# A change to a kernel

A Trainium2 kernel in Tile for eight cores. Each change is traced through the code before it is run; then its result is given, and at the end why.

## The inputs

From the reference program:

~~~python
D_MODEL = 2048
BATCH = 1
SEQ = 256
DEPTH = 1
GRID_W = 64
CTX_LEN = 256
HEAD_DIM = 128
MIX_WIDTH = D_MODEL
ATT_HEADS = MIX_WIDTH // 2 // HEAD_DIM
KV_HEADS = ATT_HEADS // 4
GROUP = ATT_HEADS // KV_HEADS
M_HEADS = (MIX_WIDTH - ATT_HEADS * HEAD_DIM) // HEAD_DIM
ATT_Q_W = ATT_HEADS * HEAD_DIM
KV_W = KV_HEADS * HEAD_DIM
M_W = M_HEADS * HEAD_DIM
N_GATES = 4 * M_HEADS
PROJ_WIDTH = ATT_Q_W + 2 * KV_W + 4 * M_W + N_GATES
SPLIT_POINTS = (ATT_Q_W, ATT_Q_W + KV_W, ATT_Q_W + 2 * KV_W, ATT_Q_W + 2 * KV_W + 2 * M_W,
                ATT_Q_W + 2 * KV_W + 3 * M_W, ATT_Q_W + 2 * KV_W + 4 * M_W)
AXIS_DIM = HEAD_DIM // 2
ROPE_THETA = 10000.0
Q_BLOCK = 128
MLSTM_CHUNK = 64
CONV_K = 5
D_FF = 256 * ((8 * D_MODEL // 3 + 255) // 256)
N_MOD = 9
RMS_EPS = 1e-6
kernel_name = 'hybrid_gqa_mlstm_macaron_dit_layer'
_drawn_inputs = setup_float32
def setup_float32(seed: int = 0) -> dict:
    key = jax.random.key(0)
    ks = jax.random.split(key, 20)
    D = D_MODEL
    nrm = lambda k, shape, scale: jax.random.normal(k, shape, jnp.float32) * scale
    f_bias = jnp.linspace(3.0, 6.0, M_HEADS, dtype=jnp.float32)
    gate_sel = jnp.array([0.0, 1.0, 0.0, 1.0], jnp.float32)
    gate_b = (nrm(ks[16], (DEPTH, 4, M_HEADS), 0.1)
              + gate_sel[None, :, None] * f_bias[None, None, :]).reshape(DEPTH, N_GATES)
    return {
        'x': nrm(ks[0], (BATCH, SEQ, D), 1.0),
        'c': nrm(ks[1], (BATCH, D), 1.0),
        'ctx': nrm(ks[2], (BATCH, CTX_LEN, D), 1.0),
        'c_ctx': nrm(ks[3], (D,), 1.0),
        'w_mod': nrm(ks[4], (DEPTH, D, N_MOD * D), 0.5 * D ** -0.5),
        'b_mod': nrm(ks[5], (DEPTH, N_MOD * D), 0.02),
        'g_norm': 1.0 + nrm(ks[6], (DEPTH, 3, D), 0.02),
        'w_ffn1_up': nrm(ks[7], (DEPTH, D, 2 * D_FF), D ** -0.5),
        'w_ffn1_down': nrm(ks[8], (DEPTH, D_FF, D), D_FF ** -0.5),
        'w_ffn2_up': nrm(ks[9], (DEPTH, D, 2 * D_FF), D ** -0.5),
        'w_ffn2_down': nrm(ks[10], (DEPTH, D_FF, D), D_FF ** -0.5),
        'w_in': nrm(ks[11], (DEPTH, D, PROJ_WIDTH), D ** -0.5),
        'q_gain': 1.0 + nrm(ks[12], (DEPTH, HEAD_DIM), 0.02),
        'k_gain': 1.0 + nrm(ks[13], (DEPTH, HEAD_DIM), 0.02),
        'conv_w': nrm(ks[14], (DEPTH, CONV_K, 2 * M_W), CONV_K ** -0.5),
        'conv_b': nrm(ks[15], (DEPTH, 2 * M_W), 0.02),
        'gate_b': gate_b,
        'm_gain': 1.0 + nrm(ks[17], (DEPTH, M_W), 0.02),
        'w_out': nrm(ks[18], (DEPTH, MIX_WIDTH, D), MIX_WIDTH ** -0.5),
        'g_final': 1.0 + nrm(ks[19], (D,), 0.02),
    }
def setup_float32(seed=0):
    import zlib
    import numpy as np
    out = dict(_drawn_inputs(seed))
    spreads = {}
    factors = {'b_mod': 3.204,
     'g_norm': 8.0,
     'q_gain': 8.0,
     'k_gain': 8.0,
     'conv_b': 64.0,
     'm_gain': 64.0,
     'g_final': 8.395,
     'conv_w': 4.446}
    for name, (base, spread) in spreads.items():
        noise = np.random.default_rng([zlib.crc32(name.encode()), seed]).standard_normal(out[name].shape)
        drawn = base * np.exp(spread * noise) if base else spread * noise
        out[name] = __import__('jax').numpy.asarray(drawn.astype(out[name].dtype))
    for name, factor in factors.items():
        out[name] = (out[name] * factor).astype(out[name].dtype)
    return out
def setup_inputs():
    return {k: jnp.asarray(v).astype(jnp.bfloat16) for k, v in setup_float32(0).items()}
~~~

## The kernel

This version passes the check below. Parts that the changes do not touch are left out, as marked.

~~~python
import math
import numpy as np
import ml_dtypes
import concourse.bass as bass
from concourse import mybir
F32 = mybir.dt.float32
BF = mybir.dt.bfloat16
ALU = mybir.AluOpType
ACT = mybir.ActivationFunctionType
AX = mybir.AxisListType
GROUPS = [list(range(8))]
D = 2048
KT = 16
# ... lines 14 to 16 left out
LNSC = -0.5 * math.log(128.0)
# ... lines 18 to 49 left out
def kernel(tc, ins, outs):
# ... lines 51 to 58 left out
    with es:
        cp = es.enter_context(tc.sbuf_pool(name="const", bufs=1))
        wp = es.enter_context(tc.sbuf_pool(name="weights", bufs=1))
        xp = es.enter_context(tc.sbuf_pool(name="acts", bufs=1))
        sp = es.enter_context(tc.sbuf_pool(name="scratch", bufs=2))
        ps = es.enter_context(tc.psum_pool(name="ps", bufs=8))
        def bank(shape, dt=F32, name="bank"):
            return ps.tile(shape, dt, name=name, tag="b")
        def after(ins, earlier):
            tc.add_manual_dep(ins.ins, earlier.ins.name, mybir.DependencyInfo(mybir.DependencyClass.Sync, mybir.DependencyReason.DATA), reason="load pacing")
        held = []
# ... lines 70 to 76 left out
        def woven(t, src):
            paced(t, src)
            for _ in range(3):
# ... lines 80 to 88 left out
        def t8(shape, name):
            return xp.tile(shape, BF, name=name, tag="a8", bufs=4)
        ident = cp.tile([128, 128], BF, name="ident")
        load(ident[:], tabs["ident_b"][:, :])
# ... lines 93 to 107 left out
        def load_wmod(ms, slot, ld=load):
# ... lines 109 to 114 left out
        def load_wu(name, i, qs, t=None, ld=load, slot=0):
            w = ins[name][0].rearrange("(k p) (h c) -> p h k c", p=128, h=2)
            o, n = PIECES[i]
            if t is None:
# ... lines 119 to 139 left out
        lnsc = cp.tile([128, 1], F32, name="lnsc")
        nc.gpsimd.memset(lnsc[:], LNSC)
        gcols = cp.tile([128, 2, 128], F32, name="gcols")
        nc.gpsimd.memset(gcols[:], 0.0)
        def rsqrt_cols(dst, ssq, n, tag):
            p, f = dst.shape[0], dst.shape[1]
            ms = sp.tile([128, 2], F32, name="ms_" + tag, tag="ms")
            nc.vector.tensor_scalar(ms[0:p, 0:f], ssq, 1.0 / n, EPS, op0=ALU.mult, op1=ALU.add)
            nc.gpsimd.tensor_tensor(dst, ms[0:p, 0:f], nhalf[0:p, 0:f], op=ALU.pow)
        def rsqrt_act(dst, ssq, n, tag):
            p = dst.shape[0]
            nc.scalar.activation(dst, ssq, ACT.Ln, scale=1.0 / n, bias=epsc[0:p])
            nc.scalar.activation(dst, dst, ACT.Exp, scale=-0.5)
# ... lines 153 to 155 left out
        def evac(dst, src):
            evac_flip[0] ^= 1
            if evac_flip[0]:
                nc.scalar.activation(dst, src, ACT.Copy)
            else:
                nc.vector.tensor_copy(dst, src)
        E_ = mybir.EngineType
        region = [None]
        def fixed_order(*more):
            if region[0] is not None:
                region[0].close()
            region[0] = ExitStack()
            region[0].enter_context(tc.manual_schedule(engines={E_.PE, E_.Activation, E_.SP, E_.Pool, *more}))
        fixed_order()
# ... lines 170 to 174 left out
        pbm = bank([128, 64], BF, "pbm")
        bmT = cp.tile([128, 2, 9], F32, name="bmT")
        for j in range(2):
            nc.tensor.transpose(pbm[:, j * 16:j * 16 + 9], bm[:, j * 128:(j + 1) * 128], ident[0:9, 0:9])
        nc.vector.tensor_copy(bmT[:], pbm[:, 0:32].rearrange("p (j m) -> p j m", j=2)[:, :, 0:9])
        pgn = bank([128, 64], BF, "pgn")
        nc.tensor.transpose(pgn[:, 0:48], gn[:], ident[0:48, 0:48])
        gT = cp.tile([128, 3, 8, 2], F32, name="gT")
        nc.vector.tensor_copy(gT[:].rearrange("p i r j -> p (i r j)"), pgn[:, 0:48])
        def mods_matmul(wts, n, tag):
            pm = bank([128, n, 2, 2, 2], F32, "pm" + tag)
            def run(ms):
                for _ in one_by_one(ms):
# ... lines 188 to 195 left out
        def mods_gather(pm, n, m0, tag):
            mine = cp.tile([128, n, 2, 2], F32, name="mine" + tag)
            for mi in range(n):
                nc.vector.tensor_tensor(mine[:, mi], pm[:, mi, :, 0],
                                        bmT[:, :, m0 + mi].unsqueeze(2).to_broadcast([128, 2, 2]), op=ALU.add)
            nc.vector.tensor_tensor(mine[:], mine[:], pm[:, :, :, 1], op=ALU.add)
# ... lines 202 to 206 left out
        def mods(wts, m0, tag):
            pm, run, _ = mods_matmul(wts, len(wts), tag)
            run(range(len(wts)))
            return mods_gather(pm, len(wts), m0, tag)
        last_gain = [None]
        def gains_of(ev, ms, mg, i, vs, tag):
            res = {}
            for v in vs:
                G = cp.tile([128, 8, 2], F32, name=f"G{tag}{v}")
                nc.vector.scalar_tensor_tensor(G[:], in0=ev[:, :, mg, :, v], scalar=1.0, in1=gT[:, i], op0=ALU.add, op1=ALU.mult)
                S = cp.tile([128, 8, 2], F32, name=f"S{tag}{v}")
# ... lines 218 to 220 left out
        def gate_of(ev, m, v, half, tag):
            g = cp.tile([128, 8, 2], F32, name=f"gate{tag}{v}")
            nc.vector.tensor_scalar(g[:], ev[:, :, m, :, v], 0.5 if half else 1.0, None, op0=ALU.mult)
            return g[:].rearrange("p r j -> p (r j)")
        xn = [t8([128, 8, 512], f"xn{q}") for q in range(2)]
        for v in range(2):
            x = xt[v]
            ssq = sp.tile([128, 2], F32, name="ssqx", tag="ssqx")
# ... lines 229 to 231 left out
            r = sp.tile([128, 2], F32, name="rx", tag="rx")
            rsqrt_cols(r[:], ssq[:], D, "x")
            for tt in range(2):
                nc.vector.tensor_scalar(x[:, tt], x[:, tt], r[:, tt:tt + 1], None, op0=ALU.mult)
        def flip_tokens(q):
            for v in range(2):
                for tt in range(2):
                    pt = bank([128, 8, 128], BF, "ptx")
                    for kk in range(8):
                        k = q * 8 + kk
                        nc.tensor.transpose(pt[:, kk, :], xt[v][:, tt, k * 128:(k + 1) * 128], ident[:])
                    evac(xn[q][:, :, v * 256 + tt * 128:v * 256 + (tt + 1) * 128], pt[:])
        def modulate(q):
            for kk in range(8):
                for v in range(2):
                    G, S = gs1[v]
                    k = q * 8 + kk
                    h = xn[q][:, kk, v * 256:(v + 1) * 256]
                    nc.vector.tensor_scalar(h, h, G[:, k:k + 1], S[:, k:k + 1], op0=ALU.mult, op1=ALU.add)
# ... lines 251 to 269 left out
        edir = cp.tile([64, 2, 128], F32, name="edir")
        small.append(lambda: load(edir[:].rearrange("p a b -> p (a b)"), tabs["edir_f"][:, :]))
# ... lines 272 to 308 left out
        def mixer_constants():
# ... lines 310 to 312 left out
            pcw = bank([128, 64], BF, "pcw")
            nc.tensor.transpose(pcw[:, 0:13], cw[:], ident[0:13, 0:13])
            nc.tensor.transpose(pcw[:, 16:32], gfr[:], ident[0:16, 0:16])
            nc.vector.tensor_copy(cwT[:], pcw[:, 0:13])
            nc.vector.tensor_scalar(cb40[:], pcw[:, 10:12], 40.0, None, op0=ALU.add)
            nc.vector.tensor_copy(gfT[:], pcw[:, 16:32])
            for i in range(10):
                nc.vector.tensor_scalar(dg[:, i, :], ident[:], cwT[:, i:i + 1], None, op0=ALU.mult)
            for w in range(2):
                for tt in range(2):
                    nc.gpsimd.tensor_tensor(ropeg[:, w, tt, 0], rope[:, tt, 0], gains[:, w], op=ALU.mult)
                    gsw = gains[:, w].rearrange("p (a s d) -> p a s d", a=2, s=2)
                    for s in range(2):
                        nc.gpsimd.tensor_tensor(
                            ropeg[:, w, tt, 1].rearrange("p (a s d) -> p a s d", a=2, s=2)[:, :, s],
                            rope[:, tt, 1].rearrange("p (a s d) -> p a s d", a=2, s=2)[:, :, s],
                            gsw[:, :, 1 - s], op=ALU.mult)
        def ffn_up(act, wu, rhs, n, name, mid=None, rstd=None, first=0):
            for i, t in list(enumerate(wu))[first:]:
                wr = None
                if i == 2:
# ... lines 334 to 336 left out
                    if mid is not None:
                        mid()
                nb = 4 if i < 2 else 3
                banks = [bank([128, n], F32, "pu") for _ in range(nb)]
                for k in range(KT):
                    if k == 4 and i == 0 and mid is not None and rstd is not None:
# ... lines 343 to 346 left out
                for f in range(2):
                    m = 128 if i < 2 or f == 0 else 64
                    pa = banks[2 * f]
                    pb = banks[2 * f + 1][0:m, :] if m == 128 else pa[64:128, :]
                    s = sp.tile([128, 512], F32, name="silu_s", tag="silu_s", bufs=2)
                    if rstd is None:
                        nc.scalar.activation(s[0:m, 0:n], pa[0:m, :], ACT.Silu)
                        nc.vector.tensor_tensor(act[0:m, i * 2 + f, :], s[0:m, 0:n], pb, op=ALU.mult)
                        continue
                    w = n - 1
                    sh = sp.tile([128, 2], F32, name="shift", tag="shift")
                    nc.vector.tensor_copy(sh[0:m, 0:1], pa[0:m, w:n])
                    nc.vector.tensor_tensor(s[0:m, 0:w], pa[0:m, 0:w], rstd[0:m], op=ALU.mult)
                    nc.scalar.activation(s[0:m, 0:w], s[0:m, 0:w], ACT.Silu, bias=sh[0:m, 0:1])
                    nc.vector.tensor_copy(sh[0:m, 1:2], pb[:, w:n])
                    u = s[:, w:2 * w]
                    nc.vector.tensor_tensor(u[0:m], pb[:, 0:w], rstd[0:m] if m == 128 else rstd[64:128], op=ALU.mult)
                    nc.vector.scalar_tensor_tensor(act[0:m, i * 2 + f, :], in0=u[0:m], scalar=sh[0:m, 1:2], in1=s[0:m, 0:w], op0=ALU.add, op1=ALU.mult)
        def ffn_tiles(act, wd, o):
            def f(tt):
                t = slice(o + tt, o + 256, 2)
                return [(act[:, i, t], wd[:, i, :]) for i in range(6)]
            return f
        def down_block(part, c, tt, kl):
            b = bank([128, 512], F32, "pd")
# ... lines 372 to 374 left out
        def new_part():
            return sp.tile([128, 2, 512], BF, name="part", tag="part", bufs=4)
        class Reduce:
# ... lines 378 to 382 left out
            def wait(self, c):
                self.cc.wait_inc(self.sems[c], self.incs[c], acquire=[self.recv[:, :, c * 512:(c + 1) * 512]])
        class Gather:
            def __init__(self, cc, every, sems):
                self.cc, self.every, self.sems, self.incs = cc, every, sems, {}
            def send(self, q, h):
                ks = slice(q * 8, (q + 1) * 8)
                dst = self.every[:].rearrange("p k (r t) -> p k r t", r=8)
                self.incs[q] = self.cc.remote_dma_broadcast_einops(dst[:, ks], h[:, ks], remote_sem=self.sems[q], repeat="R p k t -> S p k R t")
            def wait(self, q):
                self.cc.wait_inc(self.sems[q], self.incs[q], acquire=[self.every[:, q * 8:(q + 1) * 8]])
        def bc(a, n):
            return a.unsqueeze(2).to_broadcast([128, n, 32])
        class Own:
            def __init__(self, recv, gate, prev, G, tag, xtag, raw=False):
                self.recv, self.gate, self.prev, self.G, self.tag = recv, gate, prev, G, tag
                self.x = cp.tile([128, KT, 32], F32, name="x" + tag, tag=xtag)
                self.xg = sp.tile([128, KT, 32], BF if raw else F32, name="xg" + tag, tag="hown" if raw else "xg", bufs=1)
                self.sq = sp.tile([128, KT, 32], BF, name="sq" + tag, tag="sq")
            def block(self, c, eng=nc.gpsimd):
                ks = slice(c * 4, c * 4 + 4)
                sm = bank([128, 4, 32], F32, "psum_" + self.tag)
                for kk in range(4):
                    k = c * 4 + kk
                    for tt in range(2):
                        nc.tensor.matmul(sm[:, kk, tt::2], lhsT=self.recv[:, tt, k * 128:(k + 1) * 128], rhs=sel[:], start=True, stop=True)
                x = self.x[:, ks]
                nc.vector.tensor_tensor(x, sm[:], bc(self.gate[:, ks], 4), op=ALU.mult)
                nc.vector.tensor_tensor(x, x, self.prev[:, ks], op=ALU.add)
                nc.scalar.activation(self.sq[:, ks], x, ACT.Square)
                return eng.tensor_tensor(self.xg[:, ks], x, bc(self.G[:, ks], 4), op=ALU.mult)
            def rstd(self):
                p = bank([128, 32], F32, "pssq")
                for k in range(KT):
                    nc.tensor.matmul(p[:], lhsT=ones_b[:, 0:128], rhs=self.sq[:, k, :], start=(k == 0), stop=(k == KT - 1))
                r = sp.tile([128, 32], F32, name="r" + self.tag, tag="r32")
                rsqrt_act(r[:], p[:], D, self.tag)
                return r
            def half(self, q, r, S, h, eng=nc.vector):
                ks = slice(q * 8, (q + 1) * 8)
                g = self.xg[:, ks]
                eng.tensor_tensor(g, g, r[:].unsqueeze(1).to_broadcast([128, 8, 32]), op=ALU.mult)
                return eng.tensor_tensor(h[:, ks], g, bc(S[:, ks], 8), op=ALU.add)
            def new_h(self):
                return sp.tile([128, KT, 32], BF, name="h" + self.tag, tag="hown", bufs=1)
        fixed_order(E_.DVE)
# ... lines 429 to 432 left out
        pt = bank([128, KT, 64], BF, "pxo")
        for k in range(KT):
            nc.tensor.transpose(pt[:, k, :], xown[:, k * 128:(k + 1) * 128], ident[0:64, 0:64])
# ... lines 436 to 439 left out
        kT = cp.tile([128, 512], BF, name="kT")
# ... lines 441 to 445 left out
            return h[:, k, tt * 128:(tt + 1) * 128]
        v4 = lambda a: a.rearrange("p (a s d) -> p a s d", a=2, s=2)
        def head_rstd(srcs):
            ssq = sp.tile([128, 2], F32, name="hssq", tag="hssq")
            junk = sp.tile([128, 128], BF, name="hjunk", tag="hjunk")
            n = len(srcs)
            for i, src in enumerate(srcs):
                nc.scalar.activation(junk[:], src, ACT.Square, accum_out=ssq[:, i:i + 1])
            rsqrt_act(ssq[:, 0:n], ssq[:, 0:n], HD, "h")
            return ssq
        def roped(dst, src, r, which, tt):
            t1 = sp.tile([128, 128], F32, name="ro1", tag="ro1")
            t2 = sp.tile([128, 128], F32, name="ro2", tag="ro2")
            nc.vector.scalar_tensor_tensor(t1[:], in0=src, scalar=r, in1=ropeg[:, which, tt, 0], op0=ALU.mult, op1=ALU.mult)
# ... lines 460 to 466 stand in the diff
                nc.tensor.matmul(pm[:], lhsT=wi2[:, k, cols], rhs=h[:, k], start=(k == 0), stop=(k == KT - 1))
            pad = sp.tile([128, 260], BF, name="cpad", tag="cpad")
            nc.gpsimd.memset(pad[:, 0:2], 0.0)
            nc.gpsimd.memset(pad[:, 258:260], 0.0)
            nc.scalar.activation(pad[:, 2:258], pm[:], ACT.Copy)
            return pad
        def conv_mm(pad, wi0, i):
            pc = bank([128, 256], F32, "pcv")
            for j in range(5):
                nc.tensor.matmul(pc[:], lhsT=dg[:, wi0 + j, :], rhs=pad[:, j:j + 256], start=(j == 0), stop=(j == 4))
            e = sp.tile([128, 256], F32, name="cexp", tag="f256")
            return pc, e
        def conv_silu(dst, pc, e, i):
            nc.scalar.activation(e[:], pc[:], ACT.Relu, bias=cb40[:, i:i + 1])
            nc.scalar.activation(e[:], e[:], ACT.Exp, scale=-1.0, bias=c40[:])
            nc.scalar.activation(e[:], e[:], ACT.Ln, bias=1.0)
            nc.scalar.activation(e[:], e[:], ACT.Exp, scale=-1.0)
            nc.vector.scalar_tensor_tensor(dst, in0=pc[:], scalar=cwT[:, 10 + i:11 + i], in1=e[:], op0=ALU.add, op1=ALU.mult)
        cum_rows = cp.tile([64, 256], F32, name="cum")
        nc.gpsimd.memset(cum_rows[:], 0.0)
        Mr = cp.tile([64, 256], F32, name="Mr")
        nc.gpsimd.memset(Mr[:], 0.0)
        arows = {}
        for t in "cl":
            arows[t] = cp.tile([64, 256], F32, name="arow" + t, tag="arow")
        def gate_copy(src, tt):
            nc.scalar.activation(gcols[:, tt, 0:128:32], src, ACT.Copy)
        def gate_tr():
            pg = bank([128, 256], F32, "pg")
            for tt in range(2):
                nc.tensor.transpose(pg[:, tt * 128:(tt + 1) * 128], gcols[:, tt], ident_f[:])
            return pg
        def gate_rows(pg, t):
            ln = sp.tile([64, 256], F32, name="gln", tag="gln", bufs=1)
            nc.scalar.activation(ln[:], pg[0:64, :], ACT.Abs, bias=gbc[0:64])
            nc.scalar.activation(ln[:], ln[:], ACT.Exp, scale=-1.0)
            nc.scalar.activation(ln[:], ln[:], ACT.Ln, bias=1.0)
            a, cum = arows[t], cum_rows
            nc.scalar.activation(a[:], pg[64:128, :], ACT.Identity, bias=gbc[64:128])
            lf = sp.tile([64, 256], F32, name="glf", tag="glf", bufs=1)
            nc.vector.tensor_scalar(lf[:], pg[0:64, :], gbc[0:64], 0.0, op0=ALU.add, op1=ALU.min)
            nc.vector.tensor_tensor(lf[:], lf[:], ln[:], op=ALU.subtract)
            nc.vector.tensor_tensor_scan(cum[0:1, :], ones_b[0:1, :], lf[0:1, :], 0.0, op0=ALU.mult, op1=ALU.add)
            nc.vector.tensor_tensor_scan(cum[32:33, ::-1], ones_b[32:33, :], lf[32:33, ::-1], 0.0, op0=ALU.mult, op1=ALU.add)
            nc.vector.tensor_tensor(a[:], a[:], cum[:], op=ALU.subtract)
            return a, cum
        def columns(row, name):
            p = bank([128, 2, 64], F32, "p" + name)
            for b in range(2):
                nc.tensor.transpose(p[:, b, :], row[:, b * 128:(b + 1) * 128], ident_f[0:64, 0:64])
            t = cp.tile([128, 2, 2], F32, name=name)
            nc.vector.tensor_copy(t[:].rearrange("p d b -> p b d"), p[:, :, 0:64:32])
            return t
        mt = cp.tile([64, 1], F32, name="mt")
        m0 = cp.tile([64, 1], F32, name="m0")
        nc.vector.memset(m0[:], 0.0)
        nmt = cp.tile([64, 1], F32, name="nmt")
        kns = []
# ... lines 525 to 535 stand in the diff
            gate_copy(pb[:, 128:132], tt)
            r = head_rstd([pb[:, 0:128]])
            kn = sp.tile([128, 128], BF, name="kn", tag="kn", bufs=4)
            nc.vector.scalar_tensor_tensor(kn[:], in0=pb[:, 0:128], scalar=r[:, 0:1], in1=gains[:, 1], op0=ALU.mult, op1=ALU.mult)
            nc.scalar.activation(vall[:, tt, :], pb[:, 132:260], ACT.Copy)
            nc.vector.tensor_copy(vm[:, tt, 0:128], pb[:, 260:388])
            kns.append(kn)
        own_c = Own(None, gate_of(evB, 0, 0, True, "f1"), xT[:, :, 0:32], gs2[0][0], "c1", "xa")
        own_l = Own(None, gate_of(evB, 0, 1, True, "f1"), xT[:, :, 32:64], gs2[1][0], "l1", "xb")
        recv_c, recv_l, hc, hl = t8([128, 2, D], "recv_c"), t8([128, 2, D], "recv_l"), t8([128, KT, 256], "hc"), t8([128, KT, 256], "hl")
        own_c.recv, own_l.recv = recv_c, recv_l
        tiles_c, tiles_l = ffn_tiles(act1, wd1, 0), ffn_tiles(act1, wd1, 256)
        with tc.collective(replica_groups=GROUPS, shared_outs=[recv_c[:], recv_l[:], hc[:], hl[:]], sems=12, stream="mid") as cc:
            red_c, red_l = Reduce(cc, recv_c, cc.sems[0:4]), Reduce(cc, recv_l, cc.sems[4:8])
            ag_c, ag_l = Gather(cc, hc, cc.sems[8:10]), Gather(cc, hl, cc.sems[10:12])
            for c in range(4):
                part = new_part()
                for tt in range(2):
                    down_block(part, c, tt, tiles_c(tt))
                red_c.send(c, part)
                if c >= 2:
                    red_c.wait(c - 2)
                    own_c.block(c - 2, nc.vector)
            part = new_part()
            down_block(part, 0, 0, tiles_l(0))
            red_c.wait(2)
            own_c.block(2, nc.vector)
            down_block(part, 0, 1, tiles_l(1))
            red_c.wait(3)
            red_l.send(0, part)
            own_c.block(3, nc.vector)
# ... lines 567 to 570 left out
            for q in range(2):
                own_c.half(q, r_c, gs2[0][1], h_c)
# ... lines 573 to 577 left out
                gently(wo[:, i], ins["w_out"][0][bass.ds(pid * 128 + i * 1024, 128), :])
            down_block(part, 1, 1, tiles_l(1))
            red_l.send(1, part)
            part = new_part()
            for tt in range(2):
                down_block(part, 2, tt, tiles_l(tt))
            red_l.send(2, part)
            ag_c.wait(0)
            ag_c.wait(1)
            red_l.wait(0)
            part = new_part()
            down_block(part, 3, 0, tiles_l(0))
            own_l.block(0, nc.vector)
            down_block(part, 3, 1, tiles_l(1))
# ... lines 592 to 614 stand in the diff
            nc.vector.tensor_scalar(mt[:], mt[:], 0.0, None, op0=ALU.max)
# ... lines 616 to 621 stand in the diff
        fixed_order()
        def latent_mm(tt, c, n, extra=None):
            pb = bank([128, n], F32, "plat")
            for k in range(KT):
                nc.tensor.matmul(pb[:], lhsT=tview(hl, tt, k), rhs=wi1[:, k, c:c + n], start=(k == 0), stop=(k == KT - 1), skip_group_check=True)
                if extra is not None:
                    some(extra, 2)
            return pb
        def latent_heads(pb, tt):
            gate_copy(pb[:, 256:260], tt)
            r = head_rstd([pb[:, 0:128], pb[:, 128:256]])
            res = []
            for which in (0, 1):
                kn = sp.tile([128, 128], BF, name="kn", tag="kn", bufs=4)
                roped(kn[:], pb[:, which * 128:(which + 1) * 128], r[:, which:which + 1], which, tt)
                res.append(kn)
            return res
        def latent_values(tt, extra=None):
            pb = latent_mm(tt, 260, 256, extra)
            nc.scalar.activation(vm[:, 2 + tt, 0:128], pb[:, 128:256], ACT.Copy)
            nc.scalar.activation(vall[:, 2 + tt, :], pb[:, 0:128], ACT.Copy)
        def latent_tr(kn, tt):
            pk = bank([128, 2, 128], BF, "pkT")
            for which in (0, 1):
                nc.tensor.transpose(pk[:, which], kn[which][:], ident[:])
            nc.scalar.activation(qT[:, tt * 128:(tt + 1) * 128], pk[:, 0], ACT.Copy)
            nc.vector.tensor_copy(kT[:, 256 + tt * 128:256 + (tt + 1) * 128], pk[:, 1])
        E = cp.tile([128, 2, 256], F32, name="E", tag="E")
        Fl = cp.tile([128, 2, 256], F32, name="Fl")
        qE = cp.tile([128, 2, 256], BF, name="qE")
        W = cp.tile([128, 2, 384], BF, name="W")
        def decay_mm(d):
# ... lines 654 to 744 stand in the diff
            nc.tensor.matmul(p[:, d, :], lhsT=c0, rhs=qE[:, d], start=(d == 0), stop=False, skip_group_check=True)
            nc.tensor.matmul(p[:, d, :], lhsT=vs(sA), rhs=W[:, d, 0:256], start=False, stop=False, skip_group_check=True)
            nc.tensor.matmul(p[:, d, tB], lhsT=vs(sB), rhs=W[:, d, 256:384], start=False, stop=True, skip_group_check=True)
        def soft(pa, mx):
            P = sp.tile([128, 512], BF, name="P", tag="silu_s", bufs=2)
            sm_ = sp.tile([128, 1], F32, name="sm_", tag="sm_")
            nc.scalar.activation(P[:], pa[:], ACT.Exp, bias=mx[:], scale=scale, accum_out=sm_[:])
            nc.vector.reciprocal(sm_[:], sm_[:])
            nc.vector.tensor_scalar(P[:], P[:], sm_[:], None, op0=ALU.mult)
            return P
        def weigh(P, tt):
            pp = bank([128, 4, 128], BF, "pPT")
            for kt in range(4):
                nc.tensor.transpose(pp[:, kt, :], P[:, kt * 128:(kt + 1) * 128], ident[:])
            PT = sp.tile([128, 4, 128], BF, name="PT", tag="sq")
            nc.vector.tensor_copy(PT[:], pp[:])
            return PT
        def values(PT, tt):
            po = bank([128, 128], F32, "po")
# ... lines 764 to 770 stand in the diff
        pden = bank([128, 2, 256], F32, "pden")
        den = cp.tile([128, 2, 256], F32, name="den", tag="E")
        for d in range(2):
            mix(pden, d, lambda s: ones_b[:, 0:128], C0[:, d, 128:129].to_broadcast([128, 128]))
            nc.scalar.activation(den[:, d], pden[:, d], ACT.Abs)
            nc.vector.scalar_tensor_tensor(den[:, d], in0=den[:, d], scalar=1e18, in1=Fl[:, d], op0=ALU.min, op1=ALU.max)
            mix(pnum, d, lambda s: vm[:, 2 + s, 0:128], C0[:, d, 0:128])
        PT0 = weigh(P0, 0)
        PT1 = weigh(P1, 1)
        pmo = bank([128, 256], F32, "pmo")
        rest = some_c((3,))
        for k in range(KT):
            nc.tensor.matmul(pmo[:], lhsT=wi2[:, k, 0:128], rhs=hl[:, k], start=(k == 0), stop=(k == KT - 1), skip_group_check=True)
            some(rest, 2)
        for d in range(2):
            nc.scalar.activation(den[:, d], den[:, d], ACT.Ln)
            nc.scalar.activation(den[:, d], den[:, d], ACT.Exp, scale=-1.0)
            nc.vector.tensor_tensor(den[:, d], pnum[:, d], den[:, d], op=ALU.mult)
        hs = cp.tile([128, 256], F32, name="hs", tag="wrow")
        nc.vector.tensor_tensor(hs[:], den[:, 0], den[:, 1], op=ALU.add)
        hsq = sp.tile([128, 256], BF, name="hsq", tag="hsq", bufs=1)
# ... lines 792 to 796 left out
        nc.scalar.activation(gmo[:], gmo[:], ACT.Exp, scale=-1.0)
        nc.scalar.activation(gmo[:], gmo[:], ACT.Ln, bias=1.0)
        nc.scalar.activation(gmo[:], gmo[:], ACT.Exp, scale=-1.0)
        pms = bank([128, 256], F32, "pms")
        nc.tensor.matmul(pms[:], lhsT=ones_b[:, 0:128], rhs=hsq[:], start=True, stop=True)
        rm = sp.tile([128, 256], F32, name="rm", tag="f256")
        rsqrt_act(rm[:], pms[:], HD, "m")
        nc.vector.scalar_tensor_tensor(hs[:], in0=gmo[:], scalar=cwT[:, 12:13], in1=hs[:], op0=ALU.mult, op1=ALU.mult)
        nc.vector.tensor_tensor(mixT[:, 1], hs[:], rm[:], op=ALU.mult)
        evC = mods_gather(pmC, 4, 5, "C")
        wu2 = [load_wu("w_ffn2_up", 0, range(4), None, paced, 0)]
        fixed_order(E_.DVE)
        gs3 = gains_of(evC, 1, 2, 2, (1,), "n3")
        gate_m = gate_of(evC, 0, 1, False, "m")
        gate_f2 = gate_of(evC, 3, 1, True, "f2")
        recv_m = t8([128, 2, D], "recv_m")
        h3 = t8([128, KT, 264], "h3")
        nc.vector.tensor_copy(h3[:, :, 256], gs3[1][1])
        recv_f, fin = t8([128, 2, D], "recv_f"), t8([128, 2, D], "fin")
        own_m = Own(recv_m, gate_m, own_l.x[:], gs3[1][0], "x2", "xa", True)
        own_f = Own(recv_f, gate_f2, own_m.x[:], gfT[:], "x3", "rope", True)
        r_all = cp.tile([128, 8, 32], F32, name="r_all", tag="arow")
        with tc.collective(replica_groups=GROUPS, shared_outs=[recv_m[:], h3[:, :, 0:256], r_all[:]], sems=9, stream="out") as cc:
            red_m = Reduce(cc, recv_m, cc.sems[0:4])
            banks = {(c, tt): bank([128, 512], F32, "pd") for c in range(4) for tt in range(2)}
            for i in range(2):
                for c in range(4):
                    part = new_part() if i else None
                    for tt in range(2):
                        nc.tensor.matmul(banks[c, tt][:], lhsT=mixT[:, i, tt::2], rhs=wo[:, i, c * 512:(c + 1) * 512], start=(i == 0), stop=(i == 1))
                        if i:
                            evac(part[:, tt], banks[c, tt][:])
                    if i:
                        red_m.send(c, part)
            dst = h3[:, :, 0:256].rearrange("p k (r t) -> p k r t", r=8)
            incs = []
            for c in range(4):
                red_m.wait(c)
                sent = own_m.block(c, nc.vector)
                ks = slice(c * 4, c * 4 + 4)
                incs.append(cc.remote_dma_broadcast_einops(dst[:, ks], own_m.xg[:, ks], remote_sem=cc.sems[4 + c], repeat="R p k t -> S p k R t"))
# ... lines 838 to 841 left out
            def send_rstd():
                r_m = own_m.rstd()
                act_tables("silu_and_others")
                inc_r = cc.remote_dma_broadcast_einops(r_all[:], r_m[:], remote_sem=cc.sems[8], repeat="R p t -> S p R t")
                cc.wait_inc(cc.sems[8], inc_r, acquire=[r_all[:]])
            act2 = xp.tile([128, 6, 256], BF, name="act2", tag="act")
            nc.gpsimd.memset(act2[64:128, 5], 0.0)
            ffn_up(act2, wu2[0:1], lambda k: h3[:, k, 0:257], 257, "u2", send_rstd, r_all[:].rearrange("p r t -> p (r t)"))
        yo = cp.tile([32, D], BF, name="yo", tag="own")
        fin_r = cp.tile([128, 2, 16], F32, name="fin_r")
        with tc.collective(replica_groups=GROUPS, shared_outs=[recv_f[:], fin[:], fin_r[:]], sems=9, stream="last") as cc:
            red_f = Reduce(cc, recv_f, cc.sems[0:4])
            ffn_up(act2, wu2, lambda k: h3[:, k, 0:257], 257, "u2", None, r_all[:].rearrange("p r t -> p (r t)"), 1)
# ... lines 855 to 857 left out
            def rows_of(c):
                py = bank([32, 4, 128], BF, "py")
                for kk in range(4):
                    nc.tensor.transpose(py[:, kk, :], own_f.xg[:, c * 4 + kk, :], ident[:])
                cols = slice(c * 512, (c + 1) * 512)
# ... lines 863 to 865 left out
            prr = bank([32, 16], F32, "prr")
# ... lines 867 to 869 left out
            for c in range(4):
                part = new_part()
                if c == 0:
                    bs = [bank([128, 512], F32, "pd") for _ in range(2)]
# ... lines 874 to 886 left out
                if c >= 1:
                    red_f.wait(c - 1)
                    own_f.block(c - 1, nc.vector)
            rows_of(2)()
            squares(range(12))
            red_f.wait(3)
            own_f.block(3, nc.vector)
            squares(range(12, KT))
            send_rows = rows_of(3)
            rr = sp.tile([32, 16], F32, name="rr", tag="r32")
# ... lines 897 to 904 left out
        def scaled(eng, a, cols):
            y = fin[:, a, cols]
            if eng is nc.scalar:
                nc.scalar.activation(y, y, ACT.Copy, scale=fin_r[:, a, 0:1])
            else:
                nc.vector.tensor_scalar(y, y, fin_r[:, a, 0:1], None, op0=ALU.mult)
        scaled(nc.vector, 0, slice(0, 1024))
        scaled(nc.vector, 1, slice(0, 1024))
        load(ov[:, :, 0:1024], fin[:, :, 0:1024])
        scaled(nc.scalar, 0, slice(1024, 1536))
        scaled(nc.scalar, 1, slice(1024, 1536))
        scaled(nc.vector, 0, slice(1536, 2048))
        scaled(nc.vector, 1, slice(1536, 2048))
        load(ov[:, :, 1024:2048], fin[:, :, 1024:2048])
        region[0].close()
~~~

## The check

Each version is built for the chip and then run in the instruction-level simulator with its race detector on. The run must end, and the outputs must be finite and agree with the reference within bounds. A version can fail by a data race, a semaphore race, a deadlock, NaN or inf, wrong values, a read of memory that it has not written, or a refusal by the build. The simulator fills memory that was never written with NaN and refuses most reads of bytes that still belong to an earlier tile. Tile gives a tile its slot at its first write; tiles of one tag take their slots in the order in which the code first writes them, while other ready work may be reordered; a deadlock over slots is found when the kernel is built.

## Change 1, to the kernel above

~~~diff
--- before.py
+++ after.py
@@ -460,7 +460,7 @@
             for s in range(2):
                 nc.vector.scalar_tensor_tensor(v4(t2[:])[:, :, s], in0=v4(src)[:, :, 1 - s], scalar=r,
                                                in1=v4(ropeg[:, which, tt, 1])[:, :, s], op0=ALU.mult, op1=ALU.mult)
-            nc.vector.tensor_tensor(dst, t1[:], t2[:], op=ALU.add)
+            nc.gpsimd.tensor_tensor(dst, t1[:], t2[:], op=ALU.add)
         def conv_in(h, cols):
             pm = bank([128, 256], F32, "pmk")
             for k in range(KT):
@@ -525,11 +525,11 @@
         def some(it, n):
             for _ in range(n):
                 next(it, None)
-        def ctx_heads(tt, extra=None, half=None):
+        def ctx_heads(tt, extra=None, at={}):
             pb = bank([128, 388], F32, "pctx")
             for k in range(KT):
-                if k == 8 and half is not None:
-                    half()
+                if k in at:
+                    at[k]()
                 nc.tensor.matmul(pb[:], lhsT=tview(hc, tt, k), rhs=wi1[:, k, 128:516], start=(k == 0), stop=(k == KT - 1), skip_group_check=True)
                 if extra is not None:
                     some(extra, 4)
@@ -592,23 +592,19 @@
             red_l.send(3, part)
             red_l.wait(1)
             own_l.block(1, nc.vector)
-            pad_c = conv_in(hc, slice(256, 384))
-            red_l.wait(2)
-            own_l.block(2, nc.vector)
-            red_l.wait(3)
-            own_l.block(3, nc.vector)
+            def sum_l(c):
+                red_l.wait(c)
+                own_l.block(c, nc.vector)
             def send_l():
                 r_l = own_l.rstd()
                 h_l = own_l.new_h()
                 for q in range(2):
                     own_l.half(q, r_l, gs2[1][1], h_l)
                     ag_l.send(q, h_l)
-            ctx_heads(0, None, send_l)
-            pc_c, e_c = conv_mm(pad_c, 5, 1)
-            mkTc = cp.tile([128, 256], BF, name="mkTc")
-            conv_silu(mkTc[:], pc_c, e_c, 1)
+            ctx_heads(0, None, {8: lambda: sum_l(2)})
+            sum_l(3)
             pmC, _, some_c = mods_matmul(wmod2, 4, "C")
-            ctx_heads(1, some_c((0, 1)))
+            ctx_heads(1, some_c((0, 1)), {6: send_l})
             pg_c = gate_tr()
             a_c, cum_c = gate_rows(pg_c, "c")
             nc.vector.tensor_reduce(mt[:], a_c[:], axis=AX.X, op=ALU.max)
@@ -616,6 +612,10 @@
             nc.vector.tensor_tensor(m0[0:1], mt[0:1], cum_c[0:1, 255:256], op=ALU.add)
             nc.vector.tensor_tensor(m0[32:33], mt[32:33], cum_c[32:33, 0:1], op=ALU.add)
             nc.vector.tensor_scalar(nmt[:], mt[:], -1.0, None, op0=ALU.mult)
+            pad_c = conv_in(hc, slice(256, 384))
+            pc_c, e_c = conv_mm(pad_c, 5, 1)
+            mkTc = cp.tile([128, 256], BF, name="mkTc")
+            conv_silu(mkTc[:], pc_c, e_c, 1)
             for q in range(2):
                 ag_l.wait(q)
             wd2 = load_wd("w_ffn2_down", paced)
@@ -654,91 +654,100 @@
             pB = bank([128, 2, 256], F32, "pB")
             nc.tensor.matmul(pB[:].rearrange("p a t -> p (a t)"), lhsT=edir[:, d, :], rhs=rows[:].rearrange("p a t -> p (a t)"), start=True, stop=True)
             return pB
-        def decay(d, pB):
+        Dms = [sp.tile([128, 384], F32, name="Dm", tag="silu_s", bufs=2) for _ in range(2)]
+        def decay_logs(d, pB):
             sA, sB = d, 1 - d
             tB = slice(sB * 128, (sB + 1) * 128)
-            Dm = sp.tile([128, 384], F32, name="Dm", tag="silu_s", bufs=2)
-            nc.vector.tensor_scalar(Dm[:, 0:256], pB[:, 0, :], acol[:, d, sA:sA + 1], 0.0, op0=ALU.add, op1=ALU.min)
-            nc.vector.tensor_scalar(Dm[:, 256:384], pB[:, 0, tB], acol[:, d, sB:sB + 1], 0.0, op0=ALU.add, op1=ALU.min)
+            nc.vector.tensor_scalar(Dms[d][:, 0:256], pB[:, 0, :], acol[:, d, sA:sA + 1], 0.0, op0=ALU.add, op1=ALU.min)
+            nc.vector.tensor_scalar(Dms[d][:, 256:384], pB[:, 0, tB], acol[:, d, sB:sB + 1], 0.0, op0=ALU.add, op1=ALU.min)
+        def decay(d, pB):
+            nc.scalar.activation(Dms[d][:], Dms[d][:], ACT.Exp, bias=lnsc[:])
             nc.scalar.activation(E[:, d], pB[:, 0, :], ACT.Exp, bias=m0s[:, d:d + 1])
-            nc.scalar.activation(Dm[:], Dm[:], ACT.Exp, bias=lnsc[:])
             nc.scalar.activation(Fl[:, d], pB[:, 1, :], ACT.Exp)
             nc.gpsimd.tensor_tensor(qE[:, d], mqT[:], E[:, d], op=ALU.mult)
-            (nc.gpsimd, nc.vector)[d].tensor_tensor(W[:, d], Dm[:], SM[:, d], op=ALU.mult)
+        fixed_order(E_.DVE)
         scale = HD ** -0.5
         mixT = cp.tile([128, 2, 256], BF, name="mixT")
         def scores(tt):
             pa = bank([128, 512], F32, "patt")
             nc.tensor.matmul(pa[:], lhsT=qT[:, tt * 128:(tt + 1) * 128], rhs=kT[:], start=True, stop=True)
             mx = sp.tile([128, 1], F32, name="mx", tag="mx")
+            return pa, mx
+        def row_max(at):
+            pa, mx = at
             nc.vector.tensor_reduce(mx[:], pa[:], axis=AX.X, op=ALU.max)
             nc.vector.tensor_scalar(mx[:], mx[:], -scale, None, op0=ALU.mult)
-            return pa, mx
         pbs = [latent_mm(tt, 0, 260) for tt in range(2)]
         kn0 = latent_heads(pbs[0], 0)
         kn1 = latent_heads(pbs[1], 1)
         pads = [conv_in(hl, slice(256, 384))]
+        pg_l = gate_tr()
+        a_l, cum_l = gate_rows(pg_l, "l")
         wrow = cp.tile([64, 256], F32, name="wrow", tag="wrow")
         nc.scalar.activation(wrow[:], a_c[:], ACT.Exp, bias=nmt[:])
-        pg_l = gate_tr()
-        a_l, cum_l = gate_rows(pg_l, "l")
         pads.append(conv_in(hl, slice(128, 256)))
         pcs = [conv_mm(pads[0], 5, 1), conv_mm(pads[1], 0, 0)]
+        nc.vector.tensor_tensor_scan(Mr[0:1, :], a_l[0:1, :], a_l[0:1, :], m0[0:1], op0=ALU.max, op1=ALU.max)
+        nc.vector.tensor_tensor_scan(Mr[32:33, ::-1], a_l[32:33, ::-1], a_l[32:33, ::-1], m0[32:33], op0=ALU.max, op1=ALU.max)
         mkT = cp.tile([128, 256], BF, name="mkT")
         mqT = cp.tile([128, 256], BF, name="mqT")
+        conv_silu(mkT[:], *pcs[0], 1)
         rows = cp.tile([64, 2, 256], F32, name="rows")
-        conv_silu(mkT[:], *pcs[0], 1)
-        conv_silu(mqT[:], *pcs[1], 0)
-        nc.vector.tensor_tensor_scan(Mr[0:1, :], a_l[0:1, :], a_l[0:1, :], m0[0:1], op0=ALU.max, op1=ALU.max)
-        nc.vector.tensor_tensor_scan(Mr[32:33, ::-1], a_l[32:33, ::-1], a_l[32:33, ::-1], m0[32:33], op0=ALU.max, op1=ALU.max)
         nc.scalar.activation(rows[:, 0], Mr[:], ACT.Copy, scale=-1.0)
         nc.vector.scalar_tensor_tensor(rows[:, 1], in0=Mr[:], scalar=-1.0, in1=cum_l[:], op0=ALU.mult, op1=ALU.subtract)
         nc.vector.tensor_scalar(rows[:, 1], rows[:, 1], 41.0, None, op0=ALU.min)
         latent_values(0)
+        latent_tr(kn0, 0)
+        latent_tr(kn1, 1)
+        for tt in range(2):
+            pk = bank([128, 128], BF, "pkT")
+            nc.tensor.transpose(pk[:], kns[tt][:], ident[:])
+            nc.vector.tensor_copy(kT[:, tt * 128:(tt + 1) * 128], pk[:])
+        pm0 = bank([128, 2], F32, "pm0")
+        for d in range(2):
+            nc.tensor.matmul(pm0[:, d:d + 1], lhsT=edir[:, d, :], rhs=m0[:], start=True, stop=True)
+        m0s = cp.tile([128, 2], F32, name="m0s")
+        nc.vector.tensor_scalar(m0s[:], pm0[:], LNSC, None, op0=ALU.add)
+        acol = columns(a_l, "acol")
         wgc = columns(wrow, "wgc")
         pkc = bank([128, 2, 128], BF, "pkc")
         for b in range(2):
             nc.tensor.transpose(pkc[:, b, :], mkTc[:, b * 128:(b + 1) * 128], ident[:])
+        conv_silu(mqT[:], *pcs[1], 0)
         kws = []
         for d in range(2):
             kw = sp.tile([128, 2, 128], BF, name="kw", tag="kw")
             for b in range(2):
                 nc.scalar.activation(kw[:, b, :], pkc[:, b, :], ACT.Copy, scale=wgc[:, d, b:b + 1])
             kws.append(kw)
-        pm0 = bank([128, 2], F32, "pm0")
-        for d in range(2):
-            nc.tensor.matmul(pm0[:, d:d + 1], lhsT=edir[:, d, :], rhs=m0[:], start=True, stop=True)
-        m0s = cp.tile([128, 2], F32, name="m0s")
-        nc.vector.tensor_scalar(m0s[:], pm0[:], LNSC, None, op0=ALU.add)
-        acol = columns(a_l, "acol")
         pBs = [decay_mm(d) for d in range(2)]
-        for tt in range(2):
-            pk = bank([128, 128], BF, "pkT")
-            nc.tensor.transpose(pk[:], kns[tt][:], ident[:])
-            nc.vector.tensor_copy(kT[:, tt * 128:(tt + 1) * 128], pk[:])
         pS = bank([128, 2, 256], F32, "pS")
         for b in range(2):
             nc.tensor.matmul(pS[:, b, :], lhsT=mkT[:, b * 128:(b + 1) * 128], rhs=mqT[:], start=True, stop=True)
         SM = cp.tile([128, 2, 384], BF, name="SM")
+        at0 = scores(0)
+        at1 = scores(1)
+        decay_logs(0, pBs[0])
+        decay_logs(1, pBs[1])
         nc.vector.tensor_tensor(SM[:, 0, 0:128], pS[:, 0, 0:128], masks[:, 0], op=ALU.mult)
         nc.scalar.activation(SM[:, 0, 128:256], pS[:, 0, 128:256], ACT.Copy)
         nc.vector.tensor_tensor(SM[:, 0, 256:384], pS[:, 1, 128:256], masks[:, 0], op=ALU.mult)
         nc.scalar.activation(SM[:, 1, 0:128], pS[:, 1, 0:128], ACT.Copy)
+        decay(0, pBs[0])
+        nc.gpsimd.tensor_tensor(W[:, 0], Dms[0][:], SM[:, 0], op=ALU.mult)
         nc.vector.tensor_tensor(SM[:, 1, 128:256], pS[:, 1, 128:256], masks[:, 1], op=ALU.mult)
         nc.vector.tensor_tensor(SM[:, 1, 256:384], pS[:, 0, 0:128], masks[:, 1], op=ALU.mult)
-        latent_tr(kn0, 0)
-        latent_tr(kn1, 1)
-        for d in range(2):
-            decay(d, pBs[d])
-        at0 = scores(0)
-        at1 = scores(1)
-        latent_values(1, some_c((2,)))
+        decay(1, pBs[1])
         C0 = cp.tile([128, 2, 129], BF, name="C0")
         for d in range(2):
             pC = bank([128, 129], F32, "pC")
             for b in range(2):
                 nc.tensor.matmul(pC[:], lhsT=kws[d][:, b, :], rhs=vm[:, b, :], start=(b == 0), stop=(b == 1))
             nc.scalar.activation(C0[:, d, :], pC[:], ACT.Copy)
+        row_max(at0)
+        nc.vector.tensor_tensor(W[:, 1], Dms[1][:], SM[:, 1], op=ALU.mult)
+        row_max(at1)
+        latent_values(1, some_c((2,)))
         def mix(p, d, vs, c0):
             sA, sB = d, 1 - d
             tB = slice(sB * 128, (sB + 1) * 128)
@@ -764,7 +773,6 @@
             for kt in range(4):
                 nc.tensor.matmul(po[:], lhsT=vall[:, kt, :], rhs=PT[:, kt, :], start=(kt == 0), stop=(kt == 3))
             nc.vector.tensor_copy(mixT[:, 0, tt * 128:(tt + 1) * 128], po[:])
-        fixed_order(E_.DVE)
         P0 = soft(*at0)
         P1 = soft(*at1)
         pnum = bank([128, 2, 256], F32, "pnum")
~~~

### Trace

1. The hunks in order.
 - `roped`: the last add into `dst` moves from `nc.vector` to `nc.gpsimd`. It touches `t1`, `t2` (tags "ro1", "ro2", two slots each) and the "kn" tile (tag "kn", `bufs=4`).
 - `ctx_heads`: `half` becomes a table `at`, keyed by `k`.
 - Collective "mid": `sum_l(2)` moves inside `ctx_heads(0)` at k=8, `sum_l(3)` follows it, and `send_l` moves to k=6 of `ctx_heads(1)`. The semaphores are those of `red_l` and `ag_l`.
 - `pad_c`, `pc_c` and `mkTc` move below the context gates (tags "cpad", "f256", "b").
 - Latent section: `Dm` becomes `Dms` (tag "silu_s", `bufs=2`). `decay` is split. `fixed_order(E_.DVE)` moves up, ahead of `pbs`. `row_max` is split from `scores`.
 - `pg_l` and `gate_rows(pg_l, "l")` now come before the `wrow` activation (tags "arow", "wrow"). The key transposes, `columns`, `mqT`, `SM`, `W` and `C0` are rearranged (tags "kn", "b").
 - The old late `fixed_order(E_.DVE)` is dropped.

2. `roped` on GpSimd. The operands `t1` and `t2` are SBUF float32 and `dst` is an SBUF bf16 tile. GpSimd cannot reach PSUM, as the Trainium skill's PSUM page states, but none of the three operands lies there. `src` in PSUM is still read only by `nc.vector.scalar_tensor_tensor`. The operands are legal. The ordering side effect is that the first write of each latent "kn" tile now sits on Pool, and Pool is in `manual_schedule` in every region.

3. `ctx_heads` and the reduces. `ctx_heads(0, None, {8: lambda: sum_l(2)})` waits chunk 2, then block 2 takes one more bank while `pctx` accumulates in its own. `red_l.send(2, part)` and `send(3, part)` are both issued before these waits. `sum_l(3)` follows, so all four blocks of `own_l.sq` and `own_l.xg` are written before `send_l` at k=6 of the second call. `own_l.rstd()` reads 16 k-tiles, all written by then. In `ctx_heads(1)` the live banks are `pmC`, `pctx` and `pssq`, well under 8. `ag_l.wait(q)` still follows both sends. Nothing fails here.

4. `mkTc`. `conv_in(hc, ...)` now runs after `gate_rows(pg_c, "c")`. `hc` was received at `ag_c.wait(0)` and `ag_c.wait(1)`. The first reader of `mkTc` is the `pkc` transpose, much later. One "cpad" and one "f256" tile are used, out of two each. This closes.

5. Tag "arow": could the new place of `wrow` meet a slot cycle?
 - The tiles are `arows[t] = cp.tile([64, 256], F32, name="arow" + t, tag="arow")` for "c" and "l".
 - The pool is `cp`, opened with `bufs=1`, and the call gives no `bufs` of its own. One slot therefore serves both tiles.
 - `arowc` takes the slot at its first write in `gate_rows(pg_c, "c")`: `nc.scalar.activation(a[:], pg[64:128, :], ACT.Identity, ...)`.
 - `arowl` needs the same slot at the same line of `gate_rows(pg_l, "l")`, and gets it only after the last reader of `arowc`.
 - The readers of `a_c` are the `tensor_reduce` into `mt`, possibly unseen lines, and `nc.scalar.activation(wrow[:], a_c[:], ACT.Exp, bias=nmt[:])`.
 - Old order: `wrow` first, then `gate_rows(pg_l, "l")`. On the Activation queue the reader came before the write that needs the slot.
 - New order: `a_l, cum_l = gate_rows(pg_l, "l")`, then `wrow = ...` and its activation. Both instructions are on ScalarE, and `E_.Activation` is in the fixed set.

6. The queue by hand. Activation reaches the Abs, Exp and Ln of `gln`, which can run because "gln" is a scratch tile whose context use is over. Next is the Identity write into `arowl`. It waits for the release of `arowc`. That release needs the `wrow` activation, which stands behind it on the same fixed queue. Neither can go first. Reordering cannot rescue it, since `fixed_order` pins Activation to the code's order. The suspicion stands as a slot deadlock that does not depend on timing.

7. Tag "kn": is the fifth tile able to get a slot?
 - Slots are four. `kns[0]` and `kns[1]` were written in `ctx_heads` and are last read by `nc.tensor.transpose(pk[:], kns[tt][:], ident[:])`, which stands after both `latent_tr` calls.
 - `kn0` takes the other two slots. `kn1` with `which=0` is the fifth tile, and its first write is now the Pool add.
 - The earliest release in PE order is `latent_tr(kn0, 0)`, which frees both `kn0` tiles.
 - Before that, PE must pass `pcs = [conv_mm(pads[0], 5, 1), ...]`, which reads `pads[0]`.
 - `pads[0]` needs `nc.gpsimd.memset(pad[:, 0:2], 0.0)`, issued by `conv_in` after `latent_heads(pbs[1], 1)`, so behind the blocked Pool add.
 - The cycle is: Pool add waits on PE `latent_tr(kn0)`, PE stands behind `conv_mm`, `conv_mm` waits on the Pool memset, and the memset stands behind the Pool add.
 - Before the change the add was on DVE, and DVE was outside the fixed set there, so Pool's memsets were not blocked and the add could be deferred. This is a second slot deadlock, from the change of engine.

8. PSUM banks in the rest. `pmC` stays live. `pcv` for `mqT` and `pkc` make 3. After `kws`, `pBs` give 3 and `pS` 4, and `at0` with `at1` give 6. `pB` and `pS` end before or at `W`, while `pC` adds one at a time. The peak stays under 8, so tag "b" adds no cycle.

9. "silu_s". `Dms[0]` and `Dms[1]` fill both slots at `decay_logs`. Their last reads are the two `W` multiplies, on Pool for 0 and DVE for 1. `P0` and `P1` are first written in `soft`, after those. The creation of `Dms` by `sp.tile` early takes no slot. This closes.

10. Data order in the decay part. `decay_logs` writes `Dms` before `decay` applies Exp with `lnsc`. `m0s`, `acol` and `mqT` are all written before `decay` reads them. `SM[:, 0]` has its three pieces written before `W[:, 0]`, and `SM[:, 1]` before `W[:, 1]`. `row_max` fills `mx` before `soft` reads it. Values would be as before if execution could get there.

11. Weighing. Steps 5 and 6 give a certain cycle over the single "arow" slot, with both ends on one fixed queue. Step 7 gives an independent cycle over the four "kn" slots, met slightly earlier in code order. Both are slot waits that no schedule satisfies, and both are found while the kernel is built, before any value or race can be examined. The forecast is a deadlock.

Verdict before the run: it deadlocks (chance of passing: 2 in 100).

### Result

The version deadlocked.

~~~text
concourse.bass_interp.DeadlockException: Deadlock detected!
Tile kn_1500 (needed by I-1506, InstTensorTensor from kernel.py::463) is waiting for a slot of tag 'kn' (without tag= or offset=, a tile's tag is its name) of pool 'scratch' (bufs=4); all of that tag's slots are held by kn_1225, kn_1358, kn_1479, kn_1486.
Tile arowl_897 (needed by I-1542, InstActivation from kernel.py::505) is waiting for a slot of tag 'arow' of pool 'const' (bufs=1); all of that tag's slots are held by arowc_896.
If the tiles on a line above must be live at the same time, raise bufs= for their tag or give some of them another tag.
Core 0, ins I-1513, InstTensorTensor from kernel.py::463 deadlocked waiting for instruction I-1506, InstTensorTensor from kernel.py::463 to start in instruction I-1513
Core 0, ins I-1532, InstMemset from kernel.py::469 deadlocked waiting for instruction I-1513, InstTensorTensor from kernel.py::463 to start in instruction I-1532
Core 0, ins I-1533, InstMemset from kernel.py::470 deadlocked waiting for instruction I-1532, InstMemset from kernel.py::469 to start in instruction I-1533
Core 0, ins I-1544, InstTensorScalarPtr from kernel.py::507 deadlocked waiting for instruction I-1542, InstActivation from kernel.py::505 to complete in instruction I-1544
Core 0, ins I-1545, InstTensorTensor from kernel.py::508 deadlocked waiting for instruction I-1544, InstTensorScalarPtr from kernel.py::507 to complete in instruction I-1545
Core 0, ins I-1546, InstTensorScalarPtr from kernel.py::509 deadlocked waiting for instruction I-1545, InstTensorTensor from kernel.py::508 to complete in instruction I-1546
Core 0, ins I-1547, InstTensorScalarPtr from kernel.py::510 deadlocked waiting for instruction I-1545, InstTensorTensor from kernel.py::508 to complete in instruction I-1547
Core 0, ins I-1547, InstTensorScalarPtr from kernel.py::510 deadlocked waiting for instruction I-1546, InstTensorScalarPtr from kernel.py::509 to start in instruction I-1547
[cut]
~~~

## Trying a fix

Steps 5 to 7 found both cycles. `arowl_897` is I-1542's wait behind `arowc_896`; `kn_1500` is I-1506's wait, with memset I-1532 behind it. The message is cut. A repair must read `a_c` before `arowl` and transpose both `kns` before the latent keys.

~~~diff
--- before.py
+++ after.py
@@ -678,4 +678,8 @@
             nc.vector.tensor_reduce(mx[:], pa[:], axis=AX.X, op=ALU.max)
             nc.vector.tensor_scalar(mx[:], mx[:], -scale, None, op0=ALU.mult)
+        for tt in range(2):
+            pk = bank([128, 128], BF, "pkT")
+            nc.tensor.transpose(pk[:], kns[tt][:], ident[:])
+            nc.vector.tensor_copy(kT[:, tt * 128:(tt + 1) * 128], pk[:])
         pbs = [latent_mm(tt, 0, 260) for tt in range(2)]
         kn0 = latent_heads(pbs[0], 0)
@@ -683,7 +687,7 @@
         pads = [conv_in(hl, slice(256, 384))]
         pg_l = gate_tr()
-        a_l, cum_l = gate_rows(pg_l, "l")
         wrow = cp.tile([64, 256], F32, name="wrow", tag="wrow")
         nc.scalar.activation(wrow[:], a_c[:], ACT.Exp, bias=nmt[:])
+        a_l, cum_l = gate_rows(pg_l, "l")
         pads.append(conv_in(hl, slice(128, 256)))
         pcs = [conv_mm(pads[0], 5, 1), conv_mm(pads[1], 0, 0)]
@@ -700,8 +704,4 @@
         latent_tr(kn0, 0)
         latent_tr(kn1, 1)
-        for tt in range(2):
-            pk = bank([128, 128], BF, "pkT")
-            nc.tensor.transpose(pk[:], kns[tt][:], ident[:])
-            nc.vector.tensor_copy(kT[:, tt * 128:(tt + 1) * 128], pk[:])
         pm0 = bank([128, 2], F32, "pm0")
         for d in range(2):
~~~

The two context slots of "kn" are freed before `pbs`, so `kn0` and `kn1` fit the four slots and Pool reaches its memsets. `wrow` reads `arowc` ahead of the Identity write into `arowl`. The early transposes hold at most two more banks beside `pmC`; the later peak is about eight, with releases earlier in each queue. `kT` has its own slot. The main risk is a fault in the rearranged decay part or a left-out line that the first deadlock hid. Chance of passing: 85 in 100.

The patched version passed the check.

The run confirms that the patch ends both slot waits; it was not on a chip, and no run tested either move alone. The patch cures the fault for the check. It gives up `gate_rows(pg_l, "l")` ahead of `wrow` and the later place of the context transposes. "A repair must" is too strong: a larger `bufs=` for "kn" and "arow" is another place to mend, if SBUF has room.

## Why change 1 failed

The rule is in the check's description and the message: a first write waits for a slot, and on a fixed queue nothing behind it can pass. Before the change the last add of `roped` was on DVE, outside the `fixed_order()` of that section, so Pool could go on to its memsets. The `wrow` activation stood before `gate_rows(pg_l, "l")`, so the last printed read of `arowc` came ahead of the write that needs its slot.

On a chip. The build stops while the instructions are being ordered, so no program exists and nothing reaches a chip.

The trace in hindsight. Steps 5 to 7 decided it. Step 8 is false where it says "The peak stays under 8" and "`pC` adds one at a time": nothing printed makes PE wait for the first `C0` copy before the second `pC`, so `pmC`, two `pB`, `pS`, two `patt` and two `pC` can make 8, which still fits `bufs=8`. The doubts about the reduces, `mkTc`, "silu_s" and the decay data are settled as harmless for the check, since the patched version leaves those lines as they were and passes. Step 5 left room for unseen readers of `a_c`, but its cycle needs only the printed one. Its list of the tiles of tag "arow" is incomplete: `r_all` has that tag too, but it is written only in the later collectives and plays no part in the cycle. Step 10 names `acol` among what `decay` reads; after the change `decay_logs` reads it, and it is written before that as well.

To carry over. When an instruction that first writes a rotating tile moves to a fixed-order engine, or the last reader of one tile of a tag moves behind the next tile's first write on such an engine, count the tag's slots and follow every queue from the blocked write to the release it needs.
